# A change to a kernel

A Trainium2 kernel in Tile for eight cores. Each change is traced through the code before it is run; then its result is given, and at the end why.

## The inputs

From the reference program:

~~~python
D_MODEL = 1024
BATCH = 1
SEQ = 256
DEPTH = 1
D_RNN = 1024
RNN_BLOCKS = 8
RNN_BW = D_RNN // RNN_BLOCKS
CONV_W = 4
LRU_C = 8.0
N_HEADS = 8
HEAD_DIM = 128
D_ATTN = N_HEADS * HEAD_DIM
MOBA_BLOCK = 256
MOBA_TOPK = 3
Q_CHUNK = 32
N_BRANCH = 2
D_FF = 2816
FFN_CONV_W = 3
D_IN = 2 * D_RNN + 3 * D_ATTN + N_BRANCH * D_MODEL
EPS = 1e-6
NEG = -1e30
kernel_name = "hybrid_rglru_moba_convffn_block"
_drawn_inputs = setup_float32
def setup_float32(seed: int = 0) -> dict:
    key = jax.random.key(0)
    ks = jax.random.split(key, 24)
    f32 = jnp.float32
    L = DEPTH
    def nrm(k, shape, scale):
        return jax.random.normal(k, shape, f32) * scale
    a0 = jax.random.uniform(ks[9], (L, D_RNN), f32, 0.9, 0.999)
    s0 = a0 ** (1.0 / LRU_C)
    lru_lambda = jnp.log(s0) - jnp.log1p(-s0)
    return {
        "x": jax.random.normal(ks[0], (BATCH, SEQ, D_MODEL), f32),
        "norm1_g": 1.0 + nrm(ks[1], (L, D_MODEL), 0.02),
        "w_in": nrm(ks[2], (L, D_MODEL, D_IN), D_MODEL ** -0.5),
        "conv_w": nrm(ks[3], (L, CONV_W, D_RNN), CONV_W ** -0.5),
        "conv_b": nrm(ks[4], (L, D_RNN), 0.01),
        "w_r": nrm(ks[5], (L, RNN_BLOCKS, RNN_BW, RNN_BW), RNN_BW ** -0.5),
        "b_r": nrm(ks[6], (L, RNN_BLOCKS, RNN_BW), 0.01),
        "w_i": nrm(ks[7], (L, RNN_BLOCKS, RNN_BW, RNN_BW), RNN_BW ** -0.5),
        "b_i": nrm(ks[8], (L, RNN_BLOCKS, RNN_BW), 0.01),
        "lru_lambda": lru_lambda,
        "q_norm_g": 1.0 + nrm(ks[10], (L, HEAD_DIM), 0.02),
        "k_norm_g": 1.0 + nrm(ks[11], (L, HEAD_DIM), 0.02),
        "w_proj_rnn": nrm(ks[12], (L, D_RNN, D_MODEL), D_RNN ** -0.5),
        "w_proj_attn": nrm(ks[13], (L, D_ATTN, D_MODEL), D_ATTN ** -0.5),
        "w_out": nrm(ks[14], (L, D_MODEL, D_MODEL), D_MODEL ** -0.5),
        "norm2_g": 1.0 + nrm(ks[15], (L, D_MODEL), 0.02),
        "w_up": nrm(ks[16], (L, D_MODEL, D_FF), D_MODEL ** -0.5),
        "w_gate": nrm(ks[17], (L, D_MODEL, D_FF), D_MODEL ** -0.5),
        "ffn_conv_w": nrm(ks[18], (L, FFN_CONV_W, D_FF), FFN_CONV_W ** -0.5),
        "ffn_conv_b": nrm(ks[19], (L, D_FF), 0.01),
        "w_down": nrm(ks[20], (L, D_FF, D_MODEL), D_FF ** -0.5),
    }
def setup_float32(seed=0):
    import zlib
    import numpy as np
    out = dict(_drawn_inputs(seed))
    spreads = {}
    factors = {'norm1_g': 7.048,
     'conv_b': 3.859,
     'b_r': 47.921,
     'b_i': 42.222,
     'q_norm_g': 8.0,
     'k_norm_g': 8.0,
     'norm2_g': 15.332,
     'ffn_conv_b': 43.837}
    for name, (base, spread) in spreads.items():
        noise = np.random.default_rng([zlib.crc32(name.encode()), seed]).standard_normal(out[name].shape)
        drawn = base * np.exp(spread * noise) if base else spread * noise
        out[name] = __import__('jax').numpy.asarray(drawn.astype(out[name].dtype))
    for name, factor in factors.items():
        out[name] = (out[name] * factor).astype(out[name].dtype)
    return out
def setup_inputs():
    return {k: jnp.asarray(v).astype(jnp.bfloat16) for k, v in setup_float32(0).items()}
~~~

## The kernel

This version passes the check below.

~~~python
from concourse import mybir
import concourse.bass as bass
from concourse.masks import make_identity
BF = mybir.dt.bfloat16
F32 = mybir.dt.float32
A = mybir.AluOpType
AF = mybir.ActivationFunctionType
X = mybir.AxisListType.X
C8 = ("core_a", "core_b", "hbm")
EPS = 1e-6
NEG = -1e30
def input_shard_spec():
    return {
        "conv_w": (None, None, C8), "conv_b": (None, C8),
        "w_r": (None, C8, None, None), "b_r": (None, C8, None),
        "w_i": (None, C8, None, None), "b_i": (None, C8, None),
        "lru_lambda": (None, C8), "norm2_g": (None, C8),
        "w_proj_rnn": (None, None, C8), "w_proj_attn": (None, None, C8), "w_out": (None, None, C8),
        "w_up": (None, None, C8), "w_gate": (None, None, C8),
        "ffn_conv_w": (None, None, C8), "ffn_conv_b": (None, C8),
        "w_down": (None, C8, None),
    }
def kernel(tc, ins, outs):
    nc = tc.nc
    ET = mybir.EngineType
    V, S, G, T = nc.vector, nc.scalar, nc.gpsimd, nc.tensor
    FT = [128, 128, 96]
    H = [slice(0, 128), slice(128, 256)]
    Q = [slice(q * 64, q * 64 + 64) for q in range(4)]
    def after(inst, *earlier):
        for e in earlier:
            tc.add_manual_dep(inst.ins, e.ins.name,
                              mybir.DependencyInfo(mybir.DependencyClass.Sync, mybir.DependencyReason.DATA),
                              reason="paced load")
    with tc.sbuf_pool(name="sb", bufs=1) as sb, tc.psum_pool(name="ps", bufs=1) as ps, \
            tc.manual_schedule(engines={ET.PE, ET.DVE, ET.Activation, ET.Pool}):
        n_mm = [0]
        def pt(shape, dt=F32, tag="mm", bufs=5):
            n_mm[0] += 1
            return ps.tile(shape, dt, name=f"{tag}{n_mm[0]}", tag=tag, bufs=bufs)
        def tpt(shape, dt=BF):
            return pt(shape, dt, "tp", 2)
        def st(shape, dt, name):
            return sb.tile(shape, dt, name=name)
        warm = ps.tile([128, 512], F32, name="warm")
        n_w = [0]
        def heat(src, n, cols):
            for _ in range(n):
                T.matmul(warm[:, 0:cols], lhsT=src[:, 0:128], rhs=src[:, 0:cols], start=True, stop=True)
        hot = st([128, 512], BF, "hot")
        V.memset(hot[:], 0.0)
        cst = st([128, 4], F32, "cst")
        V.memset(cst[:, 0:1], 1e-30)
        V.memset(cst[:, 1:2], -1.3862943611198906)
        V.memset(cst[:, 2:3], EPS)
        V.memset(cst[:, 3:4], 0.0)
        S.preload_act_table_set("natural_log_exp_and_others")
        oG = [st([128, 8, 128], BF, f"oG{h}") for h in range(2)]
        xt = [st([128, 1024], BF, f"xt{t}") for t in range(2)]
        nc.sync.dma_start(out=xt[0][:], in_=ins["x"][0, 0:128, :])
        pid = nc.sync.partition_id()
        pid_t = T.partition_id()
        S.dma_start(out=xt[1][:], in_=ins["x"][0, 128:256, :])
        def col(ap):
            return ap.rearrange("(c o) -> c o", o=1)
        pcl = st([128, 1], BF, "pcl")
        S.dma_start(out=pcl[:], in_=col(ins["lru_lambda"][0]))
        g1 = st([128, 8], BF, "g1")
        S.dma_start(out=g1[:], in_=ins["norm1_g"][0].rearrange("(p k) -> p k", k=8))
        w_in = ins["w_in"]
        def w_seg(seg, name):
            t = st([128, 8, 128], BF, name)
            nc.sync.dma_start(
                out=t[:], in_=w_in[0, :, bass.ds(pid * 128 + seg * 1024, 128)].rearrange("(p k) c -> p k c", k=8))
            return t
        wxr = w_seg(0, "wxr")
        pcc = st([128, 5], BF, "pcc")
        nc.sync.dma_start(out=pcc[:, 0:4], in_=ins["conv_w"][0].rearrange("k c -> c k"), allow_slow_non_contiguous=True)
        nc.sync.dma_start(out=pcc[:, 4:5], in_=col(ins["conv_b"][0]))
        wgr = w_seg(1, "wgr")
        wr = st([128, 128], BF, "wr")
        wi = st([128, 128], BF, "wi")
        nc.sync.dma_start(out=wr[:], in_=ins["w_r"][0, 0])
        nc.sync.dma_start(out=wi[:], in_=ins["w_i"][0, 0])
        wk = w_seg(3, "wk")
        wq = w_seg(2, "wq")
        wv = w_seg(4, "wv")
        wg0 = w_seg(5, "wg0")
        wg1 = w_seg(6, "wg1")
        fcp = st([4, 352], BF, "fcp")
        nc.sync.dma_start(out=fcp[0:3, :], in_=ins["ffn_conv_w"][0])
        nc.sync.dma_start(out=fcp[3:4, :], in_=ins["ffn_conv_b"][:, :])
        def w_proj(k):
            t = st([128, 8, 128], BF, k)
            d = nc.sync.dma_start(out=t[:], in_=ins[k][0].rearrange("(p k) c -> p k c", k=8))
            return t, d
        wa, _ = w_proj("w_proj_attn")
        wp, _ = w_proj("w_proj_rnn")
        wo, _ = w_proj("w_out")
        wu = st([128, 8, 352], BF, "wu")
        wg = st([128, 8, 352], BF, "wg")
        ld_f = []
        for w, k in ((wu, "w_up"), (wg, "w_gate")):
            src = ins[k][0].rearrange("(k p) c -> p k c", p=128)
            for j in range(4):
                ld_f.append(nc.sync.dma_start(out=w[:, j * 2:j * 2 + 2, :], in_=src[:, j * 2:j * 2 + 2, :]))
        wd, ld_d = [], []
        for f in range(3):
            w = st([FT[f], 1024], BF, f"wd{f}")
            ld_d.append(nc.sync.dma_start(out=w[:], in_=ins["w_down"][0, f * 128:f * 128 + FT[f], :]))
            wd.append(w)
        idb = st([128, 128], BF, "idb")
        make_identity(nc, idb[:])
        pcb = st([128, 2], BF, "pcb")
        pcn = st([128, 3], BF, "pcn")
        G.dma_start(out=pcn[:, 0:1], in_=col(ins["k_norm_g"][0]))
        G.dma_start(out=pcb[:, 0:1], in_=col(ins["b_r"][0, 0]))
        G.dma_start(out=pcb[:, 1:2], in_=col(ins["b_i"][0, 0]))
        G.dma_start(out=pcn[:, 1:2], in_=col(ins["q_norm_g"][0]))
        G.dma_start(out=pcn[:, 2:3], in_=col(ins["norm2_g"][0]))
        mask = st([128, 256], F32, "mask")
        G.memset(mask[:], 0.0)
        G.affine_select(out=mask[:, 128:256], in_=mask[:, 128:256], compare_op=A.is_ge, fill=NEG, base=0,
                        pattern=[[-1, 128]], channel_multiplier=1)
        mhalf = st([128, 2], F32, "mhalf")
        V.memset(mhalf[:], -0.5)
        onesm = st([128, 128], BF, "onesm")
        V.memset(onesm[:], 1.0 / 128)
        onesc = st([128, 1], BF, "onesc")
        V.memset(onesc[:], 1.0)
        xrp = st([128, 259], BF, "xrp")
        V.memset(xrp[:, 0:3], 0.0)
        upp = st([128, 3, 258], BF, "upp")
        V.memset(upp[:, :, 0:2], 0.0)
        heat(hot, 3, 512)
        idf = st([128, 128], F32, "idf")
        V.tensor_copy(out=idf[:], in_=idb[:])
        g1f = st([128, 8], F32, "g1f")
        V.tensor_copy(out=g1f[:], in_=g1[:])
        lam = st([128, 1], F32, "lam")
        V.tensor_copy(out=lam[:], in_=pcl[:])
        xT = st([128, 8, 256], BF, "xT")
        tps = [pt([128, 2, 256], BF) for b in range(4)]
        for t in range(2):
            xv = xt[t][:].rearrange("p (d k) -> p d k", k=8)
            for k in range(8):
                T.transpose(tps[k // 2][:, k % 2, H[t]], xv[:, :, k], idb[:])
        ss = st([128, 2], F32, "ss")
        junk = st([128, 1024], BF, "junk")
        ss2 = st([128, 2], F32, "ss2")
        rs = st([128, 2], F32, "rs")
        eb = st([128, 2], F32, "eb")
        sp = st([128, 8], F32, "sp")
        def xT_evac(k, e):
            src = tps[k // 2][:, k % 2, :]
            if e == "s":
                S.activation(xT[:, k, :], src, AF.Copy, scale=g1f[:, k:k + 1])
            else:
                V.tensor_scalar(out=xT[:, k, :], in0=src, scalar1=g1f[:, k:k + 1], scalar2=None, op0=A.mult)
        def rms_stats():
            S.activation(rs[:], ss[:], AF.Ln, scale=1.0 / 1024, bias=cst[:, 2:3])
            S.activation(rs[:], rs[:], AF.Exp, scale=-0.5)
        S.activation(junk[:], xt[0][:], AF.Square, accum_out=ss[:, 0:1])
        S.activation(junk[:, 0:512], xt[1][:, 0:512], AF.Square, accum_out=ss2[:, 0:1])
        V.tensor_tensor_reduce(out=junk[:, 512:1024], in0=xt[1][:, 512:1024], in1=xt[1][:, 512:1024], scale=1.0, scalar=0.0,
                               op0=A.mult, op1=A.add, accum_out=ss2[:, 1:2])
        V.tensor_add(out=ss[:, 1:2], in0=ss2[:, 0:1], in1=ss2[:, 1:2])
        rms_stats()
        for k in range(6):
            xT_evac(k, "v")
        xT_evac(6, "s")
        xT_evac(7, "s")
        S.activation(sp[:, 0:1], lam[:], AF.Abs)
        S.activation(sp[:, 1:2], sp[:, 0:1], AF.Exp, scale=-1.0)
        pc = st([128, 5], F32, "pc")
        V.tensor_copy(out=pc[:], in_=pcc[:])
        V.tensor_scalar(out=sp[:, 2:3], in0=sp[:, 1:2], scalar1=1.0, scalar2=None, op0=A.add)
        dg = st([128, 4, 128], BF, "dg")
        for j in range(3):
            V.tensor_scalar(out=dg[:, j, :], in0=idb[:], scalar1=pc[:, j:j + 1], scalar2=None, op0=A.mult)
        hb = st([128, 2], F32, "hb")
        c1 = st([128, 1], F32, "c1")
        pn = st([128, 3], F32, "pn")
        yaG = [st([128, 8, 128], BF, f"yaG{h}") for h in range(2)]
        ybG = [st([128, 8, 128], BF, f"ybG{h}") for h in range(2)]
        mgG = [st([128, 8, 64], BF, f"mgG{q}") for q in range(4)]
        x2G = [st([128, 2, 8, 64], BF, f"x2G{h}") for h in range(2)]
        sqG = st([128, 8, 2], F32, "sqG")
        rsG = [[st([128, 8, 64], BF, f"rsG{h}{c}") for c in range(2)] for h in range(2)]
        shared = yaG + ybG + mgG + x2G + [sqG] + rsG[0] + rsG[1] + oG
        with tc.collective(replica_groups=[list(range(8))], sems=20, shared_outs=[s[:] for s in shared]) as cc:
            n_s = [0]
            def send(dst, src, **kw):
                sem = cc.sems[n_s[0]]
                n_s[0] += 1
                n = cc.remote_dma_broadcast_einops(dst, src, remote_sem=sem, **kw)
                cc.wait_inc(sem, n, acquire=[dst])
            GK = dict(repeat="R (i k) f -> S (R i) k f", sizes=dict(k=8))
            GP = dict(repeat="R p f -> S p R f")
            def chan_major(w, p, ks=range(8)):
                for k in ks:
                    T.matmul(p[:], lhsT=w[:, k, :], rhs=xT[:, k, :], start=(k == 0), stop=(k == 7))
            pxr = pt([128, 256])
            rbp = pt([128, 256])
            for t in range(2):
                T.matmul(rbp[:, H[t]], lhsT=rs[:, t:t + 1].to_broadcast([128, 128]), rhs=idf[:], start=True, stop=True)
            rb = st([128, 256], F32, "rb")
            S.activation(rb[:], rbp[:], AF.Copy)
            S.activation(sp[:, 3:4], sp[:, 2:3], AF.Ln)
            S.preload_act_table_set("exp_and_others")
            chan_major(wxr, pxr)
            V.tensor_mul(out=xrp[:, 3:259], in0=pxr[:], in1=rb[:])
            V.tensor_scalar(out=dg[:, 3, :], in0=idb[:], scalar1=pc[:, 3:4], scalar2=None, op0=A.mult)
            V.scalar_tensor_tensor(out=sp[:, 4:5], in0=sp[:, 2:3], scalar=-1.0, in1=sp[:, 1:2], op0=A.add, op1=A.subtract)
            V.tensor_scalar(out=sp[:, 7:8], in0=lam[:], scalar1=-1.0, scalar2=0.0, op0=A.mult, op1=A.max)
            V.tensor_scalar(out=hb[:], in0=pcb[:], scalar1=0.5, scalar2=None, op0=A.mult)
            heat(hot, 1, 512)
            pgr = pt([128, 256])
            chan_major(wgr, pgr, range(3))
            pxa = pt([128, 256])
            for j in range(4):
                T.matmul(pxa[:], lhsT=dg[:, j, :], rhs=xrp[:, j:j + 256], start=(j == 0), stop=(j == 3))
            chan_major(wgr, pgr, range(3, 8))
            xab = st([128, 256], BF, "xab")
            V.tensor_scalar(out=xab[:], in0=pxa[:], scalar1=pc[:, 4:5], scalar2=None, op0=A.add)
            pr_ = pt([128, 256])
            T.matmul(pr_[:], lhsT=wr[:], rhs=xab[:], start=True, stop=True)
            pi_ = pt([128, 256])
            T.matmul(pi_[:], lhsT=wi[:], rhs=xab[:], start=True, stop=True)
            V.scalar_tensor_tensor(out=sp[:, 5:6], in0=sp[:, 3:4], scalar=sp[:, 4:5], in1=sp[:, 7:8], op0=A.subtract, op1=A.add)
            V.tensor_scalar(out=c1[:], in0=sp[:, 5:6], scalar1=-4.0, scalar2=None, op0=A.mult)
            V.tensor_copy(out=pn[:], in_=pcn[:])
            V.tensor_scalar(out=eb[:], in0=ss[:], scalar1=EPS / 1024, scalar2=EPS * EPS, op0=A.mult, op1=A.add)
            gr = st([128, 256], F32, "gr")
            V.tensor_mul(out=gr[:], in0=pgr[:], in1=rb[:])
            thr = st([128, 256], F32, "thr")
            S.activation(thr[:], pr_[:], AF.Tanh, bias=hb[:, 0:1], scale=0.5)
            gs = st([128, 256], F32, "gs")
            S.activation(gs[:], gr[:], AF.Square, scale=0.044715 ** 0.5)
            ar = st([128, 256], F32, "ar")
            S.activation(ar[:], thr[:], AF.Exp, bias=c1[:], scale=c1[:])
            tl = st([128, 256], F32, "tl")
            S.activation(tl[:], thr[:], AF.Tanh, bias=c1[:], scale=c1[:])
            thi = st([128, 256], F32, "thi")
            S.activation(thi[:], pi_[:], AF.Tanh, bias=hb[:, 1:2], scale=0.5)
            V.scalar_tensor_tensor(out=gs[:], in0=gs[:], scalar=1.0, in1=gr[:], op0=A.add, op1=A.mult)
            tg = st([128, 256], F32, "tg")
            S.activation(tg[:], gs[:], AF.Tanh, scale=0.7978845608028654)
            S.preload_act_table_set("natural_log_exp_and_others")
            a2 = st([128, 256], F32, "a2")
            G.tensor_mul(out=a2[:], in0=ar[:], in1=ar[:])
            pk = pt([128, 256])
            chan_major(wk, pk)
            kb = st([128, 256], BF, "kb")
            V.tensor_copy(out=kb[:], in_=pk[:])
            ksq = st([128, 256], BF, "ksq")
            V.tensor_mul(out=ksq[:], in0=kb[:], in1=kb[:])
            pq = pt([128, 256])
            chan_major(wq, pq, range(4))
            pks = tpt([128, 2], F32)
            for t in range(2):
                T.matmul(pks[:, t:t + 1], lhsT=ksq[:, H[t]], rhs=onesc[:], start=(t == 0), stop=(t == 1))
            chan_major(wq, pq, range(4, 8))
            heat(hot, 2, 512)
            rk = st([128, 2], F32, "rk")
            V.scalar_tensor_tensor(out=rk[:], in0=eb[:], scalar=128.0, in1=pks[:], op0=A.mult, op1=A.add)
            m2 = st([128, 256], F32, "m2")
            V.scalar_tensor_tensor(out=m2[:], in0=a2[:], scalar=1.0, in1=tl[:], op0=A.add, op1=A.mult)
            G.tensor_tensor(out=rk[:], in0=rk[:], in1=mhalf[:], op=A.pow)
            ix = st([128, 256], F32, "ix")
            G.tensor_scalar(out=ix[:], in0=thi[:], scalar1=1.0, scalar2=None, op0=A.add)
            G.tensor_mul(out=ix[:], in0=ix[:], in1=xab[:])
            prk = tpt([128, 256], F32)
            for t in range(2):
                T.matmul(prk[:, H[t]], lhsT=rk[:, t:t + 1].to_broadcast([128, 128]), rhs=idf[:], start=True, stop=True)
            qb = st([128, 256], BF, "qb")
            V.tensor_copy(out=qb[:], in_=pq[:])
            qsq = st([128, 256], BF, "qsq")
            V.tensor_mul(out=qsq[:], in0=qb[:], in1=qb[:])
            qT = st([128, 256], BF, "qT")
            V.tensor_scalar(out=qT[:], in0=qb[:], scalar1=pn[:, 1:2], scalar2=128 ** 0.5, op0=A.mult, op1=A.mult)
            V.scalar_tensor_tensor(out=gr[:], in0=tg[:], scalar=1.0, in1=gr[:], op0=A.add, op1=A.mult)
            pqs = tpt([128, 2], F32)
            for t in range(2):
                T.matmul(pqs[:, t:t + 1], lhsT=qsq[:, H[t]], rhs=onesc[:], start=(t == 0), stop=(t == 1))
            kT = st([128, 256], BF, "kT")
            V.scalar_tensor_tensor(out=kT[:], in0=kb[:], scalar=pn[:, 0:1], in1=prk[:], op0=A.mult, op1=A.mult)
            rqs = st([128, 2], F32, "rqs")
            V.scalar_tensor_tensor(out=rqs[:], in0=eb[:], scalar=128.0, in1=pqs[:], op0=A.mult, op1=A.add)
            heat(hot, 3, 512)
            psc = []
            for t in range(2):
                n = 128 * (t + 1)
                p = pt([128, 256])
                T.matmul(p[:, 0:n], lhsT=qT[:, H[t]], rhs=kT[:, 0:n], start=True, stop=True)
                psc.append(p)
            sm = st([128, 8], F32, "sm")
            pv = pt([128, 2, 128])
            for t in range(2):
                for k in range(8):
                    T.matmul(pv[:, t, :], lhsT=xT[:, k, H[t]], rhs=wv[:, k, :], start=(k == 0), stop=(k == 7))
            vv = st([128, 2, 128], BF, "vv")
            smk, pes = [], []
            for t in range(2):
                n = 128 * (t + 1)
                z = st([128, 256], F32, f"smk{t}")
                V.tensor_tensor_reduce(out=z[:, 0:n], in0=psc[t][:, 0:n], in1=mask[:, 256 - n:256], scale=1.0,
                                       scalar=-3e38, op0=A.add, op1=A.max, accum_out=sm[:, t:t + 1])
                smk.append(z)
            mu = st([128, 256], F32, "mu")
            S.activation(mu[:], m2[:], AF.Ln, scale=-1.0, bias=cst[:, 0:1])
            S.activation(mu[:], mu[:], AF.Exp, scale=0.5, bias=cst[:, 1:2])
            S.activation(rqs[:], rqs[:], AF.Ln)
            S.activation(rqs[:], rqs[:], AF.Exp, scale=-0.5)
            V.scalar_tensor_tensor(out=sm[:, 2:3], in0=sm[:, 0:1], scalar=-1.0, in1=rqs[:, 0:1], op0=A.mult, op1=A.mult)
            G.tensor_mul(out=ix[:], in0=ix[:], in1=mu[:])
            hh = st([128, 256], F32, "hh")
            V.tensor_tensor_scan(out=hh[:], data0=ar[:], data1=ix[:], initial=0.0, op0=A.mult, op1=A.add)
            V.scalar_tensor_tensor(out=sm[:, 3:4], in0=sm[:, 1:2], scalar=-1.0, in1=rqs[:, 1:2], op0=A.mult, op1=A.mult)
            for t in range(2):
                n = 128 * (t + 1)
                pe = st([128, 256], BF, f"pe{t}")
                S.activation(pe[:, 0:n], smk[t][:, 0:n], AF.Exp, bias=sm[:, 2 + t:3 + t], scale=rqs[:, t:t + 1],
                             accum_out=sm[:, 4 + t:5 + t])
                pes.append(pe)
            for t in range(2):
                S.activation(vv[:, t, :], pv[:, t, :], AF.Copy, scale=rs[:, t:t + 1])
            ya = [st([128, 128], BF, f"ya{h}") for h in range(2)]
            yb = [st([128, 128], BF, f"yb{h}") for h in range(2)]
            tpp = [tpt([128, 2, 128]) for t in range(2)]
            prT = [st([128, 2, 128], BF, f"prT{t}") for t in range(2)]
            py = [pt([128, 128]) for t in range(2)]
            pgb = [pt([128, 256]) for j in range(2)]
            def normalize(t):
                n = 128 * (t + 1)
                V.reciprocal(sm[:, 6 + t:7 + t], sm[:, 4 + t:5 + t])
                V.tensor_scalar(out=pes[t][:, 0:n], in0=pes[t][:, 0:n], scalar1=sm[:, 6 + t:7 + t], scalar2=None, op0=A.mult)
                for b in range(t + 1):
                    T.transpose(tpp[t][:, b, :], pes[t][:, H[b]], idb[:])
            def attn(t):
                V.tensor_copy(out=prT[t][:, 0:t + 1, :], in_=tpp[t][:, 0:t + 1, :])
                for b in range(t + 1):
                    T.matmul(py[t][:], lhsT=vv[:, b, :], rhs=prT[t][:, b, :], start=(b == 0), stop=(b == t))
            def attn_out(t):
                i = V.tensor_copy(out=yb[t][:], in_=py[t][:])
                send(ybG[t][:], yb[t][:], **GK)
                return i
            def gated_lru(h):
                V.tensor_mul(out=ya[h][:], in0=hh[:, H[h]], in1=gr[:, H[h]])
                send(yaG[h][:], ya[h][:], **GK)
            S.preload_act_table_set("gelu_apprx_tanh_and_others")
            chan_major(wg0, pgb[0])
            gated_lru(0)
            normalize(0)
            gated_lru(1)
            normalize(1)
            chan_major(wg1, pgb[1], range(1))
            attn(0)
            chan_major(wg1, pgb[1], range(1, 3))
            attn(1)
            attn_out(0)
            chan_major(wg1, pgb[1], range(3, 8))
            th = []
            def branch_gate(j):
                g = st([128, 256], F32, f"gb{j}")
                V.tensor_mul(out=g[:], in0=pgb[j][:], in1=rb[:])
                S.activation(g[:], g[:], AF.Tanh, scale=0.5)
                th.append(g)
            i_y = attn_out(1)
            after(ld_f[0], i_y)
            after(ld_f[1], i_y)
            branch_gate(0)
            branch_gate(1)
            x2b = [st([128, 128], BF, f"x2b{h}") for h in range(2)]
            m0 = st([128, 256], F32, "m0")
            m1 = [st([128, 64], F32, f"m1{q}") for q in range(4)]
            mgb = [st([128, 64], BF, f"mgb{q}") for q in range(4)]
            def proj_rnn(h):
                pa = pt([128, 128])
                for k in range(8):
                    T.matmul(pa[:], lhsT=wp[:, k, :], rhs=yaG[h][:, k, :], start=(k == 0), stop=(k == 7))
                V.scalar_tensor_tensor(out=m0[:, H[h]], in0=th[0][:, H[h]], scalar=1.0, in1=pa[:], op0=A.add, op1=A.mult)
            def merge(qs):
                for q in qs:
                    pb = pt([128, 64])
                    for k in range(8):
                        T.matmul(pb[:], lhsT=wa[:, k, :], rhs=ybG[q // 2][:, k, q % 2 * 64:q % 2 * 64 + 64],
                                 start=(k == 0), stop=(k == 7))
                    V.scalar_tensor_tensor(out=m1[q][:], in0=th[1][:, Q[q]], scalar=1.0, in1=pb[:], op0=A.add, op1=A.mult)
                for q in qs:
                    i = V.tensor_add(out=mgb[q][:], in0=m1[q][:], in1=m0[:, Q[q]])
                    send(mgG[q][:], mgb[q][:], **GK)
                return i
            proj_rnn(0)
            merge((0, 1))
            proj_rnn(1)
            i_mg = merge((2, 3))
            after(ld_f[2], i_mg)
            fT = tpt([128, 3, 4])
            for f in range(3):
                n = FT[f]
                T.transpose(fT[0:n, f, :], fcp[:, f * 128:f * 128 + n], idb[0:4, 0:4])
            txc = tpt([128, 256])
            for t in range(2):
                T.transpose(txc[:, H[t]], xt[t][:, bass.ds(pid_t * 128, 128)], idb[:])
            xcT = st([128, 256], F32, "xcT")
            S.activation(xcT[:], txc[:], AF.Copy)
            xg2 = st([128, 256], F32, "xg2")
            S.activation(xg2[:], xcT[:], AF.Copy, scale=pn[:, 2:3])
            fc = st([128, 3, 4], F32, "fc")
            V.tensor_copy(out=fc[:, 0:2, :], in_=fT[:, 0:2, :])
            V.tensor_copy(out=fc[0:96, 2, :], in_=fT[0:96, 2, :])
            hg = st([128, 1], F32, "hg")
            V.tensor_scalar(out=hg[:], in0=pn[:, 2:3], scalar1=0.5, scalar2=None, op0=A.mult)
            heat(hot, 2, 512)
            fdg = st([128, 3, 3, 128], BF, "fdg")
            def mk_fdg(f):
                n = FT[f]
                for j in range(3):
                    V.tensor_scalar(out=fdg[0:n, f, j, :], in0=idb[0:n, :], scalar1=fc[0:n, f, j:j + 1], scalar2=None, op0=A.mult)
            x2q = [st([128, 128], BF, f"x2q{h}") for h in range(2)]
            for q in range(4):
                h, hq = q // 2, slice(q % 2 * 64, q % 2 * 64 + 64)
                pw = pt([128, 64])
                for k in range(8):
                    T.matmul(pw[:], lhsT=wo[:, k, :], rhs=mgG[q][:, k, :], start=(k == 0), stop=(k == 7))
                xg = st([128, 64], BF, f"x2g{q}")
                i_x2 = V.scalar_tensor_tensor(out=xg[:], in0=pw[:], scalar=hg[:], in1=xg2[:, Q[q]], op0=A.mult, op1=A.add)
                send(x2G[h][:, q % 2, :, :], xg[:], **GP)
                V.scalar_tensor_tensor(out=x2b[h][:, hq], in0=pw[:], scalar=0.5, in1=xcT[:, Q[q]], op0=A.mult, op1=A.add)
                if q % 2:
                    S.activation(x2q[h][:], x2b[h][:], AF.Square)
            for d in ld_f[3:] + ld_d:
                after(d, i_x2)
            heat(hot, 3, 512)
            psq = tpt([128, 2], F32)
            sq = st([128, 2], F32, "sq")
            def mean_squares():
                for h in range(2):
                    T.matmul(psq[:, h:h + 1], lhsT=x2q[h][:], rhs=onesc[:], start=(h == 0), stop=(h == 1))
                V.tensor_copy(out=sq[:], in_=psq[:])
                send(sqG[:], sq[:], **GP)
            rs2 = st([128, 2], F32, "rs2")
            rb2 = []
            rhl = st([128, 4], BF, "rhl")
            def rms2():
                V.tensor_reduce(out=rs2[:], in_=sqG[:].rearrange("p r o -> p o r"), axis=X, op=A.add)
                V.tensor_scalar(out=rs2[:], in0=rs2[:], scalar1=1.0 / 1024, scalar2=EPS, op0=A.mult, op1=A.add)
                G.tensor_tensor(out=rs2[:], in0=rs2[:], in1=mhalf[:], op=A.pow)
                V.tensor_copy(out=rhl[:, 0:2], in_=rs2[:])
                V.tensor_sub(out=rhl[:, 2:4], in0=rs2[:], in1=rhl[:, 0:2])
            def rms2b():
                rp = tpt([128, 256], F32)
                for h in range(2):
                    for j in range(2):
                        T.matmul(rp[:, H[h]], lhsT=rhl[:, 2 * j + h:2 * j + h + 1].to_broadcast([128, 128]), rhs=idb[:],
                                 start=(j == 0), stop=(j == 1))
                r = st([128, 256], F32, "rb2")
                S.activation(r[:], rp[:], AF.Copy)
                for h in range(2):
                    rb2.append(r[:, H[h]])
            def ffn_mm(w, h, ks=range(8), p=None, qs=None):
                if p is None:
                    p = pt([128, 3, 128])
                for k in ks:
                    for f in (0, 2, 1):
                        n = FT[f]
                        if qs is None:
                            o, r = p[0:n, f, :], x2G[h][:, :, k, :]
                        else:
                            o, r = p[0:n, f, qs * 64:qs * 64 + 64], x2G[h][:, qs, k, :]
                        T.matmul(o, lhsT=w[:, k, f * 128:f * 128 + n], rhs=r,
                                 start=(k == 0 and f == 0 and not qs), stop=(k == 7 and f == 1))
                return p
            def up_scale(h):
                V.tensor_mul(out=upp[:, 0:2, 2 + h * 128:130 + h * 128], in0=pu[h][:, 0:2, :],
                             in1=rb2[h].unsqueeze(1).to_broadcast([128, 2, 128]))
                V.tensor_mul(out=upp[0:96, 2, 2 + h * 128:130 + h * 128], in0=pu[h][0:96, 2, :], in1=rb2[h][0:96, :])
            def conv(h):
                pcv = pt([128, 3, 128])
                for f in (0, 2, 1):
                    n = FT[f]
                    for j in range(3):
                        T.matmul(pcv[0:n, f, :], lhsT=fdg[0:n, f, j, 0:n], rhs=upp[0:n, f, h * 128 + j:h * 128 + j + 128],
                                 start=(f == 0 and j == 0), stop=(f == 1 and j == 2))
                return pcv
            def gelu(h):
                ge = st([128, 3, 128], BF, f"ge{h}")
                for f in range(3):
                    n = FT[f]
                    S.activation(ge[0:n, f, :], pcv[h][0:n, f, :], AF.Gelu_apprx_tanh, bias=fc[0:n, f, 3:4])
                return ge
            def gated(h):
                a = st([128, 3, 128], BF, f"act{h}")
                V.tensor_mul(out=a[:, 0:2, :], in0=ge[h][:, 0:2, :], in1=pg[h][:, 0:2, :])
                V.tensor_mul(out=a[0:96, 2, :], in0=ge[h][0:96, 2, :], in1=pg[h][0:96, 2, :])
                return a
            def sc_evac(eng, dst, src, h):
                if eng is S:
                    S.activation(dst, src, AF.Copy, scale=rs2[:, h:h + 1])
                else:
                    V.tensor_scalar(out=dst, in0=src, scalar1=rs2[:, h:h + 1], scalar2=None, op0=A.mult)
            def down(h, c, parts):
                ob = st([128, 8, 64], BF, f"ob{h}{c}")
                m = 8 // parts
                for g in range(parts):
                    p = pt([128, m, 64])
                    for f in range(3):
                        n = FT[f]
                        T.matmul(p[:], lhsT=act[h][0:n, f, :],
                                 rhs=wd[f][:].rearrange("p (s c) -> p s c", s=8)[:, g * m:g * m + m, c * 64:c * 64 + 64],
                                 start=(f == 0), stop=(f == 2))
                    sc_evac(S if (g + c) % 2 == 0 else V, ob[:, g * m:g * m + m, :], p[:], h)
                send(rsG[h][c][:], ob[:], rearrange="R p S f -> S p R f")
            def total(h, cs):
                n = 64 * len(cs)
                po = pt([128, n])
                for j, c in enumerate(cs):
                    o = po[:, j * 64:j * 64 + 64]
                    T.matmul(o, lhsT=x2b[h][:], rhs=idb[:, c * 64:c * 64 + 64], start=True, stop=False)
                    for r in range(8):
                        T.matmul(o, lhsT=idb[:], rhs=rsG[h][c][:, r, :], start=False, stop=(r == 7))
                fin = st([128, n], BF, f"fin{h}{cs[0]}")
                V.tensor_copy(out=fin[:], in_=po[:])
                send(oG[h][:, :, cs[0] * 64:cs[0] * 64 + n], fin[:], **GP)
            pu, pg, pcv, ge, act = [], [], [], [], []
            pu.append(ffn_mm(wu, 0, range(4), qs=0))
            mean_squares()
            for f in range(3):
                mk_fdg(f)
            rms2()
            ffn_mm(wu, 0, range(4), pu[0], qs=1)
            ffn_mm(wu, 0, range(4, 6), pu[0])
            pu.append(ffn_mm(wu, 1, range(6)))
            for h in range(2):
                ffn_mm(wu, h, range(6, 8), pu[h])
            pg.append(ffn_mm(wg, 0, range(6)))
            rms2b()
            up_scale(0)
            up_scale(1)
            ffn_mm(wg, 0, range(6, 8), pg[0])
            pg.append(ffn_mm(wg, 1, range(4)))
            pcv.append(conv(0))
            ge.append(gelu(0))
            act.append(gated(0))
            pcv.append(conv(1))
            ge.append(gelu(1))
            ffn_mm(wg, 1, range(4, 8), pg[1])
            act.append(gated(1))
            down(0, 0, 2)
            down(0, 1, 2)
            down(1, 0, 2)
            down(1, 1, 4)
            total(0, (0, 1))
            total(1, (0,))
            total(1, (1,))
        for h in range(2):
            (nc.sync if h == 0 else S).dma_start(out=outs[0][0, H[h], :], in_=oG[h][:].rearrange("p r c -> p (r c)"))
~~~

## The check

Each version is built for the chip and then run in the instruction-level simulator with its race detector on. The run must end, and the outputs must be finite and agree with the reference within bounds. A version can fail by a data race, a semaphore race, a deadlock, NaN or inf, wrong values, a read of memory that it has not written, or a refusal by the build. The simulator fills memory that was never written with NaN and refuses most reads of bytes that still belong to an earlier tile. Tile gives a tile its slot at its first write; tiles of one tag take their slots in the order in which the code first writes them, while other ready work may be reordered; a deadlock over slots is found when the kernel is built. The race detector takes semaphore waits and drains, with what follows from them, as order. Queue order serves between TensorE's matmuls and transposes, except in the row-tile case below; on another engine it does not order a compute instruction's write after an earlier compute instruction's read, whatever the distance. It also counts as data races, when nothing orders them, two engines on one PSUM bank and 32-partition quadrant, reads included; two matmuls from different row tiles of one tiling mode into one bank and quadrant; and two Pool instructions in which different Q7 cores both read or both write the same 16 partitions, the cores being counted from each operand's start partition. A wait on an engine's compute instruction covers its earlier compute instructions. Most reads of SBUF or PSUM bytes last written under another tensor's name are refused, padding included.

## Change 1, to the kernel above

~~~diff
--- before.py
+++ after.py
@@ -77,12 +77,12 @@
         pcc = st([128, 5], BF, "pcc")
         nc.sync.dma_start(out=pcc[:, 0:4], in_=ins["conv_w"][0].rearrange("k c -> c k"), allow_slow_non_contiguous=True)
         nc.sync.dma_start(out=pcc[:, 4:5], in_=col(ins["conv_b"][0]))
-        wgr = w_seg(1, "wgr")
         wr = st([128, 128], BF, "wr")
         wi = st([128, 128], BF, "wi")
         nc.sync.dma_start(out=wr[:], in_=ins["w_r"][0, 0])
         nc.sync.dma_start(out=wi[:], in_=ins["w_i"][0, 0])
         wk = w_seg(3, "wk")
+        wgr = w_seg(1, "wgr")
         wq = w_seg(2, "wq")
         wv = w_seg(4, "wv")
         wg0 = w_seg(5, "wg0")
@@ -176,6 +176,7 @@
         V.tensor_copy(out=pc[:], in_=pcc[:])
         V.tensor_scalar(out=sp[:, 2:3], in0=sp[:, 1:2], scalar1=1.0, scalar2=None, op0=A.add)
         dg = st([128, 4, 128], BF, "dg")
+        G.tensor_scalar(out=dg[:, 3, :], in0=idb[:], scalar1=pc[:, 3:4], scalar2=None, op0=A.mult)
         for j in range(3):
             V.tensor_scalar(out=dg[:, j, :], in0=idb[:], scalar1=pc[:, j:j + 1], scalar2=None, op0=A.mult)
         hb = st([128, 2], F32, "hb")
@@ -210,17 +211,16 @@
             S.preload_act_table_set("exp_and_others")
             chan_major(wxr, pxr)
             V.tensor_mul(out=xrp[:, 3:259], in0=pxr[:], in1=rb[:])
-            V.tensor_scalar(out=dg[:, 3, :], in0=idb[:], scalar1=pc[:, 3:4], scalar2=None, op0=A.mult)
             V.scalar_tensor_tensor(out=sp[:, 4:5], in0=sp[:, 2:3], scalar=-1.0, in1=sp[:, 1:2], op0=A.add, op1=A.subtract)
             V.tensor_scalar(out=sp[:, 7:8], in0=lam[:], scalar1=-1.0, scalar2=0.0, op0=A.mult, op1=A.max)
             V.tensor_scalar(out=hb[:], in0=pcb[:], scalar1=0.5, scalar2=None, op0=A.mult)
             heat(hot, 1, 512)
-            pgr = pt([128, 256])
-            chan_major(wgr, pgr, range(3))
+            pk = pt([128, 256])
+            chan_major(wk, pk, range(3))
             pxa = pt([128, 256])
             for j in range(4):
                 T.matmul(pxa[:], lhsT=dg[:, j, :], rhs=xrp[:, j:j + 256], start=(j == 0), stop=(j == 3))
-            chan_major(wgr, pgr, range(3, 8))
+            chan_major(wk, pk, range(3, 8))
             xab = st([128, 256], BF, "xab")
             V.tensor_scalar(out=xab[:], in0=pxa[:], scalar1=pc[:, 4:5], scalar2=None, op0=A.add)
             pr_ = pt([128, 256])
@@ -228,95 +228,96 @@
             pi_ = pt([128, 256])
             T.matmul(pi_[:], lhsT=wi[:], rhs=xab[:], start=True, stop=True)
             V.scalar_tensor_tensor(out=sp[:, 5:6], in0=sp[:, 3:4], scalar=sp[:, 4:5], in1=sp[:, 7:8], op0=A.subtract, op1=A.add)
+            V.tensor_copy(out=pn[:], in_=pcn[:])
             V.tensor_scalar(out=c1[:], in0=sp[:, 5:6], scalar1=-4.0, scalar2=None, op0=A.mult)
-            V.tensor_copy(out=pn[:], in_=pcn[:])
+            kb = st([128, 256], BF, "kb")
+            V.tensor_copy(out=kb[:], in_=pk[:])
             V.tensor_scalar(out=eb[:], in0=ss[:], scalar1=EPS / 1024, scalar2=EPS * EPS, op0=A.mult, op1=A.add)
-            gr = st([128, 256], F32, "gr")
-            V.tensor_mul(out=gr[:], in0=pgr[:], in1=rb[:])
+            ksq = st([128, 256], BF, "ksq")
+            V.tensor_mul(out=ksq[:], in0=kb[:], in1=kb[:])
             thr = st([128, 256], F32, "thr")
             S.activation(thr[:], pr_[:], AF.Tanh, bias=hb[:, 0:1], scale=0.5)
-            gs = st([128, 256], F32, "gs")
-            S.activation(gs[:], gr[:], AF.Square, scale=0.044715 ** 0.5)
             ar = st([128, 256], F32, "ar")
             S.activation(ar[:], thr[:], AF.Exp, bias=c1[:], scale=c1[:])
             tl = st([128, 256], F32, "tl")
             S.activation(tl[:], thr[:], AF.Tanh, bias=c1[:], scale=c1[:])
             thi = st([128, 256], F32, "thi")
             S.activation(thi[:], pi_[:], AF.Tanh, bias=hb[:, 1:2], scale=0.5)
+            pgr = pt([128, 256])
+            chan_major(wgr, pgr, range(4))
+            pks = tpt([128, 2], F32)
+            for t in range(2):
+                T.matmul(pks[:, t:t + 1], lhsT=ksq[:, H[t]], rhs=onesc[:], start=(t == 0), stop=(t == 1))
+            chan_major(wgr, pgr, range(4, 8))
+            rk = st([128, 2], F32, "rk")
+            V.scalar_tensor_tensor(out=rk[:], in0=eb[:], scalar=128.0, in1=pks[:], op0=A.mult, op1=A.add)
+            G.tensor_tensor(out=rk[:], in0=rk[:], in1=mhalf[:], op=A.pow)
+            gr = st([128, 256], F32, "gr")
+            V.tensor_mul(out=gr[:], in0=pgr[:], in1=rb[:])
+            gs = st([128, 256], F32, "gs")
+            S.activation(gs[:], gr[:], AF.Square, scale=0.044715 ** 0.5)
+            a2 = st([128, 256], F32, "a2")
+            G.tensor_mul(out=a2[:], in0=ar[:], in1=ar[:])
             V.scalar_tensor_tensor(out=gs[:], in0=gs[:], scalar=1.0, in1=gr[:], op0=A.add, op1=A.mult)
             tg = st([128, 256], F32, "tg")
             S.activation(tg[:], gs[:], AF.Tanh, scale=0.7978845608028654)
             S.preload_act_table_set("natural_log_exp_and_others")
-            a2 = st([128, 256], F32, "a2")
-            G.tensor_mul(out=a2[:], in0=ar[:], in1=ar[:])
-            pk = pt([128, 256])
-            chan_major(wk, pk)
-            kb = st([128, 256], BF, "kb")
-            V.tensor_copy(out=kb[:], in_=pk[:])
-            ksq = st([128, 256], BF, "ksq")
-            V.tensor_mul(out=ksq[:], in0=kb[:], in1=kb[:])
             pq = pt([128, 256])
             chan_major(wq, pq, range(4))
-            pks = tpt([128, 2], F32)
-            for t in range(2):
-                T.matmul(pks[:, t:t + 1], lhsT=ksq[:, H[t]], rhs=onesc[:], start=(t == 0), stop=(t == 1))
+            prk = tpt([128, 256], F32)
+            for t in range(2):
+                T.matmul(prk[:, H[t]], lhsT=rk[:, t:t + 1].to_broadcast([128, 128]), rhs=idf[:], start=True, stop=True)
             chan_major(wq, pq, range(4, 8))
-            heat(hot, 2, 512)
-            rk = st([128, 2], F32, "rk")
-            V.scalar_tensor_tensor(out=rk[:], in0=eb[:], scalar=128.0, in1=pks[:], op0=A.mult, op1=A.add)
             m2 = st([128, 256], F32, "m2")
             V.scalar_tensor_tensor(out=m2[:], in0=a2[:], scalar=1.0, in1=tl[:], op0=A.add, op1=A.mult)
-            G.tensor_tensor(out=rk[:], in0=rk[:], in1=mhalf[:], op=A.pow)
             ix = st([128, 256], F32, "ix")
             G.tensor_scalar(out=ix[:], in0=thi[:], scalar1=1.0, scalar2=None, op0=A.add)
             G.tensor_mul(out=ix[:], in0=ix[:], in1=xab[:])
-            prk = tpt([128, 256], F32)
-            for t in range(2):
-                T.matmul(prk[:, H[t]], lhsT=rk[:, t:t + 1].to_broadcast([128, 128]), rhs=idf[:], start=True, stop=True)
+            kT = st([128, 256], BF, "kT")
+            V.scalar_tensor_tensor(out=kT[:], in0=kb[:], scalar=pn[:, 0:1], in1=prk[:], op0=A.mult, op1=A.mult)
             qb = st([128, 256], BF, "qb")
             V.tensor_copy(out=qb[:], in_=pq[:])
+            qT = st([128, 256], BF, "qT")
+            V.tensor_scalar(out=qT[:], in0=qb[:], scalar1=pn[:, 1:2], scalar2=128 ** 0.5, op0=A.mult, op1=A.mult)
             qsq = st([128, 256], BF, "qsq")
             V.tensor_mul(out=qsq[:], in0=qb[:], in1=qb[:])
-            qT = st([128, 256], BF, "qT")
-            V.tensor_scalar(out=qT[:], in0=qb[:], scalar1=pn[:, 1:2], scalar2=128 ** 0.5, op0=A.mult, op1=A.mult)
-            V.scalar_tensor_tensor(out=gr[:], in0=tg[:], scalar=1.0, in1=gr[:], op0=A.add, op1=A.mult)
-            pqs = tpt([128, 2], F32)
-            for t in range(2):
-                T.matmul(pqs[:, t:t + 1], lhsT=qsq[:, H[t]], rhs=onesc[:], start=(t == 0), stop=(t == 1))
-            kT = st([128, 256], BF, "kT")
-            V.scalar_tensor_tensor(out=kT[:], in0=kb[:], scalar=pn[:, 0:1], in1=prk[:], op0=A.mult, op1=A.mult)
-            rqs = st([128, 2], F32, "rqs")
-            V.scalar_tensor_tensor(out=rqs[:], in0=eb[:], scalar=128.0, in1=pqs[:], op0=A.mult, op1=A.add)
-            heat(hot, 3, 512)
+            heat(hot, 1, 512)
             psc = []
             for t in range(2):
                 n = 128 * (t + 1)
                 p = pt([128, 256])
                 T.matmul(p[:, 0:n], lhsT=qT[:, H[t]], rhs=kT[:, 0:n], start=True, stop=True)
                 psc.append(p)
+            pqs = tpt([128, 2], F32)
+            for t in range(2):
+                T.matmul(pqs[:, t:t + 1], lhsT=qsq[:, H[t]], rhs=onesc[:], start=(t == 0), stop=(t == 1))
             sm = st([128, 8], F32, "sm")
             pv = pt([128, 2, 128])
             for t in range(2):
                 for k in range(8):
                     T.matmul(pv[:, t, :], lhsT=xT[:, k, H[t]], rhs=wv[:, k, :], start=(k == 0), stop=(k == 7))
             vv = st([128, 2, 128], BF, "vv")
+            mu = st([128, 256], F32, "mu")
+            S.activation(mu[:], m2[:], AF.Ln, scale=-1.0, bias=cst[:, 0:1])
+            S.activation(mu[:], mu[:], AF.Exp, scale=0.5, bias=cst[:, 1:2])
             smk, pes = [], []
-            for t in range(2):
+            def row_max(t):
                 n = 128 * (t + 1)
                 z = st([128, 256], F32, f"smk{t}")
                 V.tensor_tensor_reduce(out=z[:, 0:n], in0=psc[t][:, 0:n], in1=mask[:, 256 - n:256], scale=1.0,
                                        scalar=-3e38, op0=A.add, op1=A.max, accum_out=sm[:, t:t + 1])
                 smk.append(z)
-            mu = st([128, 256], F32, "mu")
-            S.activation(mu[:], m2[:], AF.Ln, scale=-1.0, bias=cst[:, 0:1])
-            S.activation(mu[:], mu[:], AF.Exp, scale=0.5, bias=cst[:, 1:2])
+            rqs = st([128, 2], F32, "rqs")
+            row_max(0)
+            V.scalar_tensor_tensor(out=rqs[:], in0=eb[:], scalar=128.0, in1=pqs[:], op0=A.mult, op1=A.add)
             S.activation(rqs[:], rqs[:], AF.Ln)
             S.activation(rqs[:], rqs[:], AF.Exp, scale=-0.5)
-            V.scalar_tensor_tensor(out=sm[:, 2:3], in0=sm[:, 0:1], scalar=-1.0, in1=rqs[:, 0:1], op0=A.mult, op1=A.mult)
-            G.tensor_mul(out=ix[:], in0=ix[:], in1=mu[:])
+            row_max(1)
+            V.tensor_mul(out=ix[:], in0=ix[:], in1=mu[:])
+            V.scalar_tensor_tensor(out=sm[:, 2:4], in0=sm[:, 0:2], scalar=-1.0, in1=rqs[:], op0=A.mult, op1=A.mult)
             hh = st([128, 256], F32, "hh")
             V.tensor_tensor_scan(out=hh[:], data0=ar[:], data1=ix[:], initial=0.0, op0=A.mult, op1=A.add)
-            V.scalar_tensor_tensor(out=sm[:, 3:4], in0=sm[:, 1:2], scalar=-1.0, in1=rqs[:, 1:2], op0=A.mult, op1=A.mult)
+            G.scalar_tensor_tensor(out=gr[:], in0=tg[:], scalar=1.0, in1=gr[:], op0=A.add, op1=A.mult)
             for t in range(2):
                 n = 128 * (t + 1)
                 pe = st([128, 256], BF, f"pe{t}")
~~~

### Trace

1. The hunks, in order.
   - Loads: `wgr = w_seg(1, "wgr")` moves behind `wk` on the sync queue.
   - `dg[:, 3, :]` moves from V to G, ahead of the V loop over `j` in 0..2.
   - `pk` takes the place of `pgr` around `pxa` (tag "mm"). `pgr` moves behind `pi_`, with `pks` (tag "tp") inside its K loop.
   - `kb`, `ksq`, `rk`, its `pow`, `gr`, `gs` and `a2` are reordered. `prk` goes inside `pq`'s K loop.
   - `kT` precedes `qb`. `pqs` follows `psc`. The `heat` counts fall.
   - `row_max(t)` becomes a function. `mu` moves up. The `ix` by `mu` product goes from G to V.
   - The two one-column negations become one on `sm[:, 2:4]`. The last `gr` update goes from V to G.

2. Does the load move break a reader? `wk` and `wgr` are separate bufs=1 tiles, each filled by its own DMA. The readers `chan_major(wk, pk, range(3))` and `chan_major(wgr, pgr, range(4))` get their waits from the tile accesses. The pacing edges `after(ld_f[0], i_y)` name later loads only. Closed.

3. Is `dg[:, 3, :]` on G written from ready bytes? `V.tensor_copy(out=pc[:], in_=pcc[:])` stands three statements above it, and `idb` comes from `make_identity` earlier. G reads `idb` (BF, SBUF) and `pc[:, 3:4]` (F32, [128,1]), and writes SBUF. No PSUM is touched, which is what the Trainium skill's PSUM page forbids to Pool. V writes columns j=0,1,2 of `dg`, disjoint from j=3. The TensorE read with `j == 3` comes later in program order, so the tracked write gates it. All operands start at partition 0, so core k works on the same 16 partitions in each of them. Closed.

4. "mm" slots, five, by first write. tps0..3 are 1-4, `rbp` is 5, `pxr` 6, `pk` 7, `pxa` 8, `pr_` 9, `pi_` 10, `pgr` 11, `pq` 12, psc0 13, psc1 14, `pv` 15, pgb0 16, pgb1 17, py0 18, py1 19.
   - `pk` (7), `pxa` (8) and `pr_` (9) need the other tps slots, released by the `xT` evacuations, all coded earlier. `pi_` (10) can take `rbp`'s slot, released by the `rb` copy.
   - `pgr` (11) needs `pxr` released: `V.tensor_mul(out=xrp...)` precedes on V and needs only `pxr` and `rb`.
   - `pq` (12) can take `pxa`'s slot, released by `xab`: `xab` precedes on V and needs `pxa`, which PE issued before `pr_`.
   - psc0 can take `pk`'s slot (read by `kb`), psc1 `pr_`'s (read by `thr`), and `pv` `pi_`'s (read by `thi`). All are coded before.
   - pgb0 waits on the `gr` multiply, pgb1 on `qb`, py0 and py1 on the row maxima.
   Each release depends only on earlier PE work.

5. "tp" slots, two: `pks`, `prk`, `pqs`, tpp0, tpp1. `pqs` needs `pks` read, which the V write of `rk` does before the `pow` that feeds `prk`. tpp0 and tpp1 need `kT` and the `rqs` read of `pqs`; both precede `normalize(0)` on V. Five mm, two tp and `warm` make 8 banks, as before.

6. Can the in-order engines form a cycle in the new middle?
   - PE: `pgr` k=0..3, then `pks` waits for `ksq`. V reaches `ksq` through `kb`, `eb`, with `xab`, `c1` and `pn` before it; none waits for `pgr` or `pks`. PE then finishes `pgr` k=4..7.
   - V: `rk` waits for `pks`; G `pow` waits for `rk`; V `gr` waits for `pgr`; ACT `gs` waits for `gr`. G's `a2` waits for `ar`, which needs `thr` and `c1`.
   - V: the `gs` update waits for ACT's Square, `m2` for `a2` and `tl`, `kT` for `prk`. `prk` waits for the `pow`, already ahead of `a2` on G.
   - `qb` waits for `pq` k=7, behind `prk` on PE. PE's `psc` waits for `qT` and `kT`, and `pqs` for `qsq`; V issues all three without needing `psc`.
   No wait points forward.

7. The tail: ACT runs `tg`, `mu` Ln, `mu` Exp, `rqs` Ln and Exp. `mu` needs `m2`, coded before. `rqs` is written by V after `row_max(0)`, then ACT works on it while V does `row_max(1)`, which needs only psc1. V's `ix` product waits for `mu` and G's `ix`; `sm[:, 2:4]` waits for ACT's `rqs`. No reverse wait.

8. Accumulation bits. `pk` is split around `pxa`, `pgr` around `pks` and `pq` around `prk`. Each inner group has its own tile and therefore bank, so its `start` clears other bits. `pks` columns 0 and 1: start at t=0 only, and column 1 finds clear bits and overwrites, as the skill's PSUM page gives for flag 0. `prk` starts twice, but nothing accumulates there. Values hold.

9. Are the fused negations right? `sm[:, 2:4]` = -1 * `sm[:, 0:2]` * `rqs`, shapes [128,2] each. `row_max(0)` and `row_max(1)` write columns 0 and 1 before it. Input and output columns are disjoint. `pe` t reads `sm[:, 2 + t:3 + t]`, the same values as before.

10. First reads. `eb` is written before `rk`; `pn` before `kT` and `qT`; `hb` before `thr`; `c1` before `ar`. `smk` is appended in order 0, 1 before the `pe` loop. The Square and Tanh on `gs` run before the natural_log preload, and the Ln and Exp of `mu` and `rqs` after it, as before.

11. `G.scalar_tensor_tensor(out=gr[:], in0=tg[:], ...)`: all three operands are SBUF F32 [128,256], in place element for element. `gr` was read by ACT's Square and V's `gs` update; both precede `tg`, for which G waits, and the tracker sees the write after those reads. `gated_lru(0)` on V reads `gr` later and gets a wait on G. Is the opcode legal on Pool? G already takes two-input and scalar forms here; the Trainium skill does not say whether this fused form is refused, and no printed line refuses it. This remains the residual risk.

12. Weighing: slots, queue orders, bits and values close. The riskiest new access is G's in-place `gr` update, closed by its wait on `tg` and by `gated_lru`'s tracked read. Some doubt stays over Pool's acceptance of the fused form. The forecast is a pass.

Verdict before the run: it passes the check (chance of passing: 83 in 100).

### Result

The version was refused by the build.

~~~text
ValueError: I-428: Engine Pool is invalid for TensorScalarPtr instruction. Must be DVE. A scalar_tensor_tensor runs only on the Vector engine (DVE), and the compiler refuses the program. Use nc.vector.scalar_tensor_tensor
~~~

## Trying a fix

The message refuses a `scalar_tensor_tensor` on engine Pool, names its instruction `TensorScalarPtr` and says that it must run on DVE. The line is the change's `G.scalar_tensor_tensor(out=gr[:], in0=tg[:], ...)`, the only use of that method on G; the kernel before the change issued the same update on V. Step 11 named this acceptance as its residual risk and left it open. Every other `scalar_tensor_tensor` stands on V. A repair that keeps the update on Pool has to form (`tg` + 1) * `gr` with instructions that Pool accepts. An immediate `G.tensor_scalar` add and a `G.tensor_mul` already do this for `ix`. Going back to V would also cure it, but would undo the move to Pool. Rewriting `tg` in place is safe, since no other instruction reads it.

~~~diff
--- before.py
+++ after.py
@@ -318,5 +318,6 @@
             hh = st([128, 256], F32, "hh")
             V.tensor_tensor_scan(out=hh[:], data0=ar[:], data1=ix[:], initial=0.0, op0=A.mult, op1=A.add)
-            G.scalar_tensor_tensor(out=gr[:], in0=tg[:], scalar=1.0, in1=gr[:], op0=A.add, op1=A.mult)
+            G.tensor_scalar(out=tg[:], in0=tg[:], scalar1=1.0, scalar2=None, op0=A.add)
+            G.tensor_mul(out=gr[:], in0=gr[:], in1=tg[:])
             for t in range(2):
                 n = 128 * (t + 1)
~~~

Both replacement forms already run on G for `ix`, all operands are F32 in SBUF from partition 0, and no new tile is added. G waits for ACT's `tg`, and `gated_lru` on V waits for the product, so no cycle arises. The rounding is that of an fp32 add and multiply. The remaining risk is `dg[:, 3, :]` on G, whose pointer scalar may share the instruction name; the message blames only the fused form. A pass is expected. Chance of passing: 86 in 100.

The patched version passed the check.

The run confirms that both replacement instructions are accepted on Pool and that the values and waits hold in the check; it was not run on a chip. It also clears the forecast's remaining risk, since `dg[:, 3, :]` still stands on G. The patch cures the fault and keeps the `gr` update on Pool. It gives up the single fused instruction for two. Another place to mend is V, at the cost of that move.

## Why change 1 failed

The rule that decides the case comes from the message: a scalar_tensor_tensor is legal on one engine only, whatever its operands, order or waits. Before the change every such call, the last `gr` update included, was issued on `V`, and that protected these lines. The other new Pool instruction, `G.tensor_scalar(out=dg[:, 3, :], ...)`, is of another form and stands in the patched version, which passed.

On a chip. The build refuses this version, so no program exists and nothing reaches a chip.

The trace in hindsight. Step 11 went wrong. It quoted the right line and asked the right question, "Is the opcode legal on Pool?", then let it go with "G already takes two-input and scalar forms here" and "no printed line refuses it". That infers from `G.tensor_mul`, `G.tensor_tensor` and `G.tensor_scalar`, which are different instructions, to a fused one that the kernel before the change never issues on `G`. Its many scalar_tensor_tensor calls all stand on `V`, this very `gr` update included. That pattern was a warning sign, though not proof. Step 12 kept the doubt but forecast a pass. The patched version shows that the separate forms were acceptable on Pool, so only the fused form had to go.

To carry over. When a change moves an instruction to another engine, check that exact opcode for that engine; Pool accepting tensor_tensor and tensor_scalar does not show that it accepts scalar_tensor_tensor, which the build allows on DVE only.
